# A change to a kernel

A Trainium2 kernel in Tile. Each change is traced through the code before it is run; then its result is given, and at the end why.

## The inputs

From the reference program:

~~~python
D_MODEL = 2048
BATCH = 1
SEQ = 512
DEPTH = 1
NORM_EPS = 1e-6
N_BRANCH = 4
BRANCH_WIDTH = D_MODEL // 2
NUM_BUCKETS = 32
MAX_DISTANCE = 128
A_QK_DIM = 64
A_V_DIM = 2 * A_QK_DIM
A_HEADS = BRANCH_WIDTH // A_V_DIM
A_WIDTH = A_HEADS * A_V_DIM
Q_BLOCK = 128
B_HEAD_DIM = 64
B_HEADS = BRANCH_WIDTH // B_HEAD_DIM
B_KV_HEADS = B_HEADS // 4
B_WIDTH = B_HEADS * B_HEAD_DIM
WINDOW = 128
C_HEAD_DIM = 64
C_HEADS = BRANCH_WIDTH // C_HEAD_DIM
C_WIDTH = C_HEADS * C_HEAD_DIM
C_GROUPS = 2
C_STATE = 128
C_CONV = 4
CHUNK = 128
C_CONV_CH = C_WIDTH + 2 * C_GROUPS * C_STATE
D_WIDTH = BRANCH_WIDTH
D_CONV = 31
IN_SPLITS = (
    2 * A_HEADS * A_QK_DIM, 2 * A_HEADS * A_QK_DIM, A_WIDTH, A_WIDTH,
    B_WIDTH, B_KV_HEADS * B_HEAD_DIM, B_KV_HEADS * B_HEAD_DIM, B_WIDTH,
    C_CONV_CH, C_HEADS, C_WIDTH,
    2 * D_WIDTH, D_WIDTH,
    N_BRANCH * D_MODEL,
)
N_IN = sum(IN_SPLITS)
kernel_name = "hybrid_diffattn_swa_ssd_conformer"
_first_inputs = setup_inputs
~~~

The reference program's inputs, by name, type and shape:

~~~text
x: float32 [1, 512, 2048]
norm_w: float32 [1, 2048]
w_in: float32 [1, 2048, 20496]
diff_lambda: float32 [1, 4, 64]
diff_subln_w: float32 [1, 128]
swa_sinks: float32 [1, 16]
ssd_conv_w: float32 [1, 4, 1536]
ssd_conv_b: float32 [1, 1536]
ssd_dt_bias: float32 [1, 16]
ssd_a_log: float32 [1, 16]
ssd_d: float32 [1, 16]
ssd_norm_w: float32 [1, 1024]
conf_conv_w: float32 [1, 31, 1024]
conf_conv_b: float32 [1, 1024]
conf_ln_w: float32 [1, 1024]
conf_ln_b: float32 [1, 1024]
w_branch: float32 [1, 4, 1024, 2048]
w_out: float32 [1, 2048, 2048]
rel_bias: float32 [32, 24]
final_norm_w: float32 [2048]
~~~

## The kernel

This version passes the check below.

~~~python
import math
from contextlib import ExitStack
import numpy as np
import concourse.bass as bass
import concourse.tile as tile
from concourse import mybir
from concourse._compat import with_exitstack
from concourse.masks import make_identity, make_upper_triangular
F32 = mybir.dt.float32
F32R = mybir.dt.float32r
BF16 = mybir.dt.bfloat16
AF = mybir.ActivationFunctionType
ALU = mybir.AluOpType
AX = mybir.AxisListType
PSUM = bass.MemoryType.PSUM
DRAM = bass.MemoryType.DRAM
P = 128
S = 512
D = 2048
NT = S // P
KT = D // P
BW = 1024
NB = BW // P
EPS = 1e-6
BIG = -1e30
LAM_INIT = 0.8 - 0.6 * math.exp(-0.3 * 0)
AQ, AK, AV, AG = 0, 1024, 2048, 3072
BQ, BK, BV, BG = 4096, 5120, 5376, 5632
CX, CB, CC = 6656, 7680, 7936
CDT, CZ = 8192, 8208
DV, DGT, DG = 9232, 10256, 11280
MG = 12304
GLA = 4
DLAG = 2
PLA = 6
def build_sequence():
    seq = []
    def proj(col):
        for half in range(2):
            seq.append(("p", col, half))
    def gates(br):
        def gate(c):
            proj(MG + br * D + c * P)
        for c in range(GLA):
            gate(c)
        for c in range(KT):
            seq.append(("u", br, c))
            if c + GLA < KT:
                gate(c + GLA)
    for g in range(2):
        proj(CB + g * P)
        proj(CC + g * P)
        for j in range(4):
            proj(CX + (g * 4 + j) * P)
        for j in range(4):
            proj(CZ + (g * 4 + j) * P)
    gates(2)
    for c in range(NB + DLAG):
        if c < NB:
            proj(DV + c * P)
            proj(DGT + c * P)
        if c >= DLAG:
            proj(DG + (c - DLAG) * P)
    gates(3)
    for h in range(8):
        proj(AQ + h * P)
        proj(AK + h * P)
        proj(AV + h * P)
        proj(AG + h * P)
    gates(0)
    for j in range(2):
        proj(BK + j * P)
        proj(BV + j * P)
    for j in range(8):
        proj(BQ + j * P)
        proj(BG + j * P)
    gates(1)
    for eb in range(3):
        for k2 in range(KT // 2):
            seq.append(("o", eb * S, k2 * 2, 2, S))
    for eh in range(2):
        for k4 in range(KT // 4):
            seq.append(("o", 3 * S + eh * 256, k4 * 4, 4, 256))
    return seq
@with_exitstack
def hybrid_trunk(ctx, tc, x, norm_w, w_in, diff_lambda, diff_subln_w, swa_sinks, ssd_conv_w,
                 ssd_conv_b, ssd_dt_bias, ssd_a_log, ssd_d, ssd_norm_w, conf_conv_w, conf_conv_b,
                 conf_ln_w, conf_ln_b, w_branch, w_out, rel_bias, final_norm_w, onehot, ext, out,
                 dbg=None):
    nc = tc.nc
    V, A, G, T = nc.vector, nc.scalar, nc.gpsimd, nc.tensor
    const = ctx.enter_context(tc.tile_pool(name="const", bufs=1))
    hp = ctx.enter_context(tc.tile_pool(name="hp", bufs=4))
    mp = ctx.enter_context(tc.tile_pool(name="mp", bufs=4))
    yp = ctx.enter_context(tc.tile_pool(name="yp", bufs=NB))
    wp = ctx.enter_context(tc.tile_pool(name="wp", bufs=3))
    tp = ctx.enter_context(tc.tile_pool(name="tp", bufs=12))
    sp = ctx.enter_context(tc.tile_pool(name="sp", bufs=4))
    ps = ctx.enter_context(tc.tile_pool(name="ps", bufs=1, space=PSUM))
    dram = ctx.enter_context(tc.tile_pool(name="dram", bufs=1, space=DRAM))
    def acc_tile():
        return ps.tile([P, S], F32, tag="acc", bufs=3, name="acc")
    def tr_tile():
        return ps.tile([P, S], F32, tag="tr", bufs=2, name="tr")
    def s_tile(m):
        return ps.tile([P, S], F32, tag=f"s{m}", name=f"s{m}")
    def o_tile():
        return ps.tile([P, S], F32, tag="o", name="o")
    def tmp(n=S):
        return tp.tile([P, 544], F32, tag="t", name="t")[:, :n]
    def keep(tag):
        return yp.tile([P, S], F32, tag=tag, name="keep_" + tag)
    def split(src, hi, lo):
        A.copy(hi, src)
        V.tensor_tensor(lo, src, hi.bitcast(F32), op=ALU.subtract)
    xt = []
    for t in range(NT):
        xx = mp.tile([P, D], F32, tag="m", name="xt")
        nc.sync.dma_start(xx, x[0, t * P:(t + 1) * P, :])
        xt.append(xx)
    nw4 = keep("yh")
    nc.scalar.dma_start(nw4[:4], bass.AP(norm_w.tensor, norm_w.offset, [[S, 4], [1, S]]))
    ident = const.tile([P, P], F32, name="ident")
    make_identity(nc, ident)
    mhalf = const.tile([P, 8], F32, name="mhalf")
    G.memset(mhalf, -0.5)
    tri = const.tile([P, P], F32, name="tri")
    anti = const.tile([P, P], F32, name="anti")
    ones = const.tile([P, P], F32, name="ones")
    rows = const.tile([P, 3, P], F32, name="rows")
    def pow_rstd(dst, src, n, scale):
        u = sp.tile([P, 8], F32, tag="pw", name="pw")
        V.tensor_scalar(u[:, :n], src, scale, EPS, op0=ALU.mult, op1=ALU.add)
        G.tensor_tensor(dst, u[:, :n], mhalf[:, :n], op=ALU.pow)
    nwb = []
    for r in range(4):
        pt = tr_tile() if r % 2 == 0 else s_tile(r // 2)
        T.matmul(pt, lhsT=ident[:4, r:r + 1].to_broadcast([4, P]), rhs=nw4[:4, :], start=True, stop=True)
        w = keep("yh")
        A.copy(w, pt)
        nwb.append(w)
    hhq = [hp.tile([P, 4, S], F32R, tag="hh", name="hh") for _ in range(4)]
    hlq = [hp.tile([P, 4, S], F32R, tag="hl", name="hl") for _ in range(4)]
    hh = [hhq[k // 4][:, k % 4, :] for k in range(KT)]
    hl = [hlq[k // 4][:, k % 4, :] for k in range(KT)]
    ssq = const.tile([P, NT, 2], F32, name="ssq")
    sst = const.tile([P, NT], F32, name="sst")
    rst = const.tile([P, NT], F32, name="rst")
    banks = [acc_tile, acc_tile, acc_tile, lambda: s_tile(0), lambda: s_tile(1), tr_tile, tr_tile, o_tile]
    for t in range(NT):
        for c in range(2):
            junk = tp.tile([P, 1088], BF16, tag="t", name="junk")[:, :2 * S]
            A.activation(junk, xt[t][:, c * 2 * S:(c + 1) * 2 * S], AF.Square, accum_out=ssq[:, t, c:c + 1])
        V.tensor_tensor(sst[:, t:t + 1], ssq[:, t, 0:1], ssq[:, t, 1:2], op=ALU.add)
        pow_rstd(rst[:, t:t + 1], sst[:, t:t + 1], 1, 1.0 / D)
        dg = tmp(P)
        V.tensor_scalar(dg, ident, rst[:, t:t + 1], None, op0=ALU.mult)
        for c in range(4):
            xw = keep("yl")
            (G if c == 3 else V).tensor_tensor(xw, xt[t][:, c * S:(c + 1) * S], nwb[c], op=ALU.mult)
            pt = banks[(t * 4 + c) % 8]()
            for b in range(4):
                T.matmul(pt[:, b * P:(b + 1) * P], lhsT=xw[:, b * P:(b + 1) * P], rhs=dg, start=True, stop=True)
            ptv = pt.rearrange("p (k r) -> p k r", k=4)
            hi = hhq[c][:, :, t * P:(t + 1) * P]
            A.copy(hi, ptv)
            V.tensor_tensor(hlq[c][:, :, t * P:(t + 1) * P], ptv, hi.bitcast(F32), op=ALU.subtract)
    make_upper_triangular(nc, tri, 1.0, True)
    G.memset(anti, 0.0)
    G.affine_select(anti, anti, [[1, P]], ALU.not_equal, 1.0, base=-(P - 1), channel_multiplier=1)
    G.memset(ones, 1.0)
    def bcast_row(ap, n, name, src=None):
        t = const.tile([P, n], F32, name=name)
        G.dma_start(t, bass.AP(ap.tensor, ap.offset, [[0, P], [1, n]]))
        return t
    VR = [("cb", ssd_conv_b, 12), ("fb", conf_conv_b, 8), ("lw", conf_ln_w, 8),
          ("lb", conf_ln_b, 8), ("sn", ssd_norm_w, 8), ("sl", diff_subln_w, 1), ("cw", ssd_conv_w, 48)]
    base, off = 0, {}
    for nm, ap, n in VR:
        G.dma_start(rows[base:base + n, 0, :], bass.AP(ap.tensor, ap.offset, [[P, n], [1, P]]))
        off[nm] = base
        base += n
    NV = base
    for a in range(2):
        G.dma_start(rows[:124, 1 + a, :],
                    bass.AP(conf_conv_w.tensor, conf_conv_w.offset + a * 124 * P, [[P, 124], [1, P]]))
    cols = const.tile([P, NV + 248], F32, name="cols")
    pt = tr_tile()
    T.transpose(pt[:, :NV], rows[:NV, 0, :], ident[:NV, :NV])
    for a in range(2):
        T.transpose(pt[:, (a + 1) * P:(a + 1) * P + 124], rows[:124, 1 + a, :], ident[:124, :124])
    V.tensor_copy(cols[:, :NV], pt[:, :NV])
    for a in range(2):
        V.tensor_copy(cols[:, NV + a * 124:NV + (a + 1) * 124], pt[:, (a + 1) * P:(a + 1) * P + 124])
    def col(nm, i):
        return cols[:, off[nm] + i:off[nm] + i + 1]
    seq = build_sequence()
    w_in_v = w_in[0].rearrange("(k p) n -> p k n", p=P)
    w_br_v = w_branch[0].rearrange("b (k p) n -> b p k n", p=P)
    w_out_v = w_out[0].rearrange("(k p) n -> p k n", p=P)
    pieces = {}
    last_w = []
    state = {"made": 0, "used": 0}
    def make_piece(i):
        key = seq[i]
        late = False
        if key[0] == "p":
            _, a, b = key
            src, sh = w_in_v[:, b * 8:(b + 1) * 8, a:a + P], [P, 8, P]
        elif key[0] == "u":
            _, a, b = key
            src, sh = w_br_v[a, :, :, b * P:(b + 1) * P], [P, 8, P]
        else:
            _, e0, k0, nk, ne = key
            src, sh = w_out_v[:, k0:k0 + nk, e0:e0 + ne], [P, nk, ne]
            late = e0 == 3 * S + 256
        raw = wp.tile(sh, F32, tag="wr", name="wr")
        nc.sync.dma_start(raw, src)
        if late:
            if not last_w:
                for _ in range(4):
                    last_w.append(mp.tile([P, 2, 4, 256], F32R, tag="m", name="last_w"))
            hi, lo = last_w[key[2] // 4][:, 0], last_w[key[2] // 4][:, 1]
        else:
            hi = wp.tile(sh, F32R, tag="wh", name="wh")
            lo = wp.tile(sh, F32R, tag="wl", name="wl")
        A.copy(hi, raw)
        V.tensor_tensor(lo, raw, hi.bitcast(F32), op=ALU.subtract)
        pieces[i] = (hi, lo)
    def next_piece(key):
        i = state["used"]
        assert seq[i] == key, (seq[i], key)
        state["used"] += 1
        while state["made"] < min(len(seq), i + PLA + 1):
            make_piece(state["made"])
            state["made"] += 1
        return pieces.pop(i)
    def gemm(acc, keys, xs):
        n = 0
        last = len(keys) * 8 - 1
        for key in keys:
            wh, wl = next_piece(key)
            for k in range(8):
                xh, xl = xs[n]
                T.matmul(acc, lhsT=wh[:, k, :], rhs=xh, start=(n == 0), stop=False)
                T.matmul(acc, lhsT=wh[:, k, :], rhs=xl, start=False, stop=False)
                T.matmul(acc, lhsT=wl[:, k, :], rhs=xh, start=False, stop=(n == last))
                n += 1
    hx = list(zip(hh, hl))
    def proj(c):
        acc = acc_tile()
        gemm(acc, [("p", c, 0), ("p", c, 1)], hx)
        return acc
    def silu_of(acc, dst):
        sg = tmp()
        A.activation(sg, acc, AF.Sigmoid)
        V.tensor_tensor(dst, acc, sg, op=ALU.mult)
    merged = [None] * KT
    def gates(br, ys, first):
        sgs = {}
        def gate(c):
            acc = proj(MG + br * D + c * P)
            sg = tmp()
            A.activation(sg, acc, AF.Sigmoid)
            sgs[c] = sg
        for c in range(GLA):
            gate(c)
        for c in range(KT):
            acc = acc_tile()
            gemm(acc, [("u", br, c)], ys)
            if first:
                if c % 4 == 0:
                    merged[c // 4] = mp.tile([P, 4, S], F32, tag="m", name="merged")
                V.tensor_tensor(merged[c // 4][:, c % 4, :], acc, sgs.pop(c), op=ALU.mult)
            else:
                u = tmp()
                V.tensor_tensor(u, acc, sgs.pop(c), op=ALU.mult)
                m = merged[c // 4][:, c % 4, :]
                G.tensor_tensor(m, m, u, op=ALU.add)
            if c + GLA < KT:
                gate(c + GLA)
    def y_pair():
        return (yp.tile([P, S], F32R, tag="yh", name="yh"), yp.tile([P, S], F32R, tag="yl", name="yl"))
    def dump(nm, ys):
        if dbg is not None and nm in dbg:
            for c, (hi, lo) in enumerate(ys):
                t = tmp()
                V.tensor_tensor(t, hi.bitcast(F32), lo.bitcast(F32), op=ALU.add)
                nc.sync.dma_start(dbg[nm][c * P:(c + 1) * P, :], t)
    def row_of_tokens(cols4):
        pt = tr_tile()
        for t in range(NT):
            T.matmul(pt[:, t * P:(t + 1) * P], lhsT=cols4[:, t:t + 1].to_broadcast([P, P]), rhs=ident,
                     start=True, stop=True)
        return pt
    alog = bcast_row(ssd_a_log, 16, "alog")
    dtb = bcast_row(ssd_dt_bias, 16, "dtb")
    drow = bcast_row(ssd_d, 16, "drow")
    neg_a = const.tile([P, 16], F32, name="neg_a")
    dcol = const.tile([P, 8], F32, name="dcol")
    dt = const.tile([P, 4, 16], F32, name="dt")
    acum = const.tile([P, 64], F32, name="acum")
    cdec = const.tile([P, 4, 16], F32, name="cdec")
    sdec = const.tile([P, 4, 16], F32, name="sdec")
    acum_d = dram.tile([64, P], F32, name="acum_d")
    def load_dt():
        raw = tmp(KT * 16).rearrange("p (k c) -> p k c", k=KT)
        G.dma_start(raw, w_in_v[:, :, CDT:CDT + 16])
        w = mp.tile([P, KT, P], F32R, tag="m", name="dtw")
        A.copy(w[:, :, 0:16], raw)
        V.tensor_tensor(w[:, :, 16:32], raw, w[:, :, 0:16].bitcast(F32), op=ALU.subtract)
        A.copy(w[:, :, 32:P].rearrange("p k (c n) -> p k c n", n=16), raw.unsqueeze(2).to_broadcast([P, KT, 6, 16]))
        return w
    def do_dt(w):
        acc = acc_tile()
        for k in range(KT):
            T.matmul(acc, lhsT=w[:, k, :], rhs=hh[k], start=(k == 0), stop=False)
            T.matmul(acc, lhsT=w[:, k, :], rhs=hl[k], start=False, stop=(k == KT - 1))
        draw = tmp()
        V.tensor_copy(draw[:32], acc[:32])
        pt = tr_tile()
        for t in range(NT):
            T.transpose(pt[:, t * 32:(t + 1) * 32], draw[:32, t * P:(t + 1) * P], ident[:32, :32])
        ptv = pt[:, :P].rearrange("p (t c) -> p t c", t=NT)
        lo = tmp(64).rearrange("p (t c) -> p t c", t=NT)
        V.tensor_copy(lo, ptv[:, :, 16:32])
        v = tmp(64).rearrange("p (t c) -> p t c", t=NT)
        V.tensor_tensor(v, ptv[:, :, 0:16], lo, op=ALU.add)
        V.tensor_tensor(v, v, dtb.unsqueeze(1).to_broadcast([P, NT, 16]), op=ALU.add)
        nabs = tmp(64).rearrange("p (t c) -> p t c", t=NT)
        V.tensor_scalar(nabs, v, -1.0, None, op0=ALU.mult)
        V.tensor_tensor(nabs, nabs, v, op=ALU.min)
        u = tmp(64).rearrange("p (t c) -> p t c", t=NT)
        A.activation(u, nabs, AF.Exp)
        den = tmp(64).rearrange("p (t c) -> p t c", t=NT)
        V.tensor_scalar(den, u, 2.0, None, op0=ALU.add)
        V.reciprocal(den, den)
        s1 = u
        V.tensor_tensor(s1, u, den, op=ALU.mult)
        s2 = den
        V.tensor_tensor(s2, s1, s1, op=ALU.mult)
        pl = nabs
        V.tensor_scalar(pl, s2, 2.0 / 17, 2.0 / 15, op0=ALU.mult, op1=ALU.add)
        for n in (13, 11, 9, 7, 5, 3, 1):
            V.tensor_tensor(pl, pl, s2, op=ALU.mult)
            V.tensor_scalar(pl, pl, 2.0 / n, None, op0=ALU.add)
        V.tensor_tensor(pl, pl, s1, op=ALU.mult)
        V.tensor_scalar(v, v, 0.0, None, op0=ALU.max)
        V.tensor_tensor(dt, v, pl, op=ALU.add)
        A.activation(neg_a, alog, AF.Exp)
        V.tensor_scalar(neg_a, neg_a, -1.0, None, op0=ALU.mult)
        da = tmp(64).rearrange("p (t c) -> p t c", t=NT)
        V.tensor_tensor(da, dt, neg_a.unsqueeze(1).to_broadcast([P, NT, 16]), op=ALU.mult)
        daf = da.rearrange("p t c -> p (t c)")
        pt = tr_tile()
        T.matmul(pt[:, 0:64], lhsT=tri, rhs=daf, start=True, stop=True)
        T.matmul(pt[:, 64:128], lhsT=ones, rhs=daf, start=True, stop=True)
        V.tensor_copy(acum, pt[:, 0:64])
        A.activation(cdec.rearrange("p t c -> p (t c)"), pt[:, 64:128], AF.Exp)
        sd = sdec.rearrange("p t c -> p (t c)")
        V.tensor_tensor(sd, pt[:, 64:128], acum, op=ALU.subtract)
        A.activation(sd, sd, AF.Exp)
        pt = tr_tile()
        T.transpose(pt[:64, :P], acum, ident)
        at = tmp(P)
        V.tensor_copy(at[:64], pt[:64, :P])
        G.dma_start(acum_d, at[:64])
        dv = drow.rearrange("p (c h) -> p c h", h=2)
        for hf in range(2):
            V.tensor_copy(dcol[hf * 64:(hf + 1) * 64, :], dv[hf * 64:(hf + 1) * 64, :, hf])
    def conv4(acc, ch, dst):
        pad = tmp(S + 3)
        G.memset(pad[:, 0:3], 0.0)
        A.copy(pad[:, 3:], acc)
        c = tmp()
        V.tensor_scalar(c, pad[:, 0:S], col("cw", ch), col("cb", ch), op0=ALU.mult, op1=ALU.add)
        for j in range(1, 4):
            V.scalar_tensor_tensor(c, pad[:, j:j + S], col("cw", j * 12 + ch), c, op0=ALU.mult, op1=ALU.add)
        sg = tmp()
        A.activation(sg, c, AF.Sigmoid)
        V.tensor_tensor(dst, c, sg, op=ALU.mult)
    ys_c = []
    dtw = load_dt()
    for g in range(2):
        bT, cT = tmp(), tmp()
        conv4(proj(CB + g * P), 8 + g, bT)
        conv4(proj(CC + g * P), 10 + g, cT)
        xT = []
        for j in range(4):
            xj = keep("yh")
            conv4(proj(CX + (g * 4 + j) * P), g * 4 + j, xj)
            xT.append(xj)
        if g == 0:
            do_dt(dtw)
        dtg = dt[:, :, g * 8:(g + 1) * 8]
        xdt = mp.tile([P, NT, S], F32, tag="m", name="xdt")
        xdec = mp.tile([P, NT, S], F32, tag="m", name="xdec")
        for j in range(4):
            pt = tr_tile()
            for t in range(NT):
                T.transpose(pt[:, t * P:(t + 1) * P], xT[j][:, t * P:(t + 1) * P], ident)
            V.tensor_tensor(xdt[:, :, j * P:(j + 1) * P].rearrange("p t (h d) -> p t h d", h=2),
                            pt.rearrange("p (t h d) -> p t h d", t=NT, h=2),
                            dtg[:, :, 2 * j:2 * j + 2].unsqueeze(3).to_broadcast([P, NT, 2, 64]), op=ALU.mult)
        for t in range(NT - 1):
            G.tensor_tensor(xdec[:, t, :].rearrange("p (h d) -> p h d", h=8),
                            xdt[:, t, :].rearrange("p (h d) -> p h d", h=8),
                            sdec[:, t, g * 8:(g + 1) * 8].unsqueeze(2).to_broadcast([P, 8, 64]), op=ALU.mult)
        btok = tmp(3 * P)
        pt = tr_tile()
        for t in range(NT - 1):
            T.transpose(pt[:, t * P:(t + 1) * P], bT[:, t * P:(t + 1) * P], ident)
        A.copy(btok, pt[:, :3 * P])
        prev = [None] * NT
        for t in range(NT - 1):
            st = s_tile(t % 2)
            T.matmul(st, lhsT=btok[:, t * P:(t + 1) * P], rhs=xdec[:, t, :], start=True, stop=True)
            pv = tmp()
            if t == 0:
                V.tensor_copy(pv, st)
            else:
                V.tensor_tensor(pv.rearrange("p (h d) -> p h d", h=8),
                                prev[t].rearrange("p (h d) -> p h d", h=8),
                                cdec[:, t, g * 8:(g + 1) * 8].unsqueeze(2).to_broadcast([P, 8, 64]), op=ALU.mult)
                V.tensor_tensor(pv, pv, st, op=ALU.add)
            prev[t + 1] = pv
        sz = []
        for j in range(4):
            z = keep("yl")
            silu_of(proj(CZ + (g * 4 + j) * P), z)
            sz.append(z)
        for t in range(NT):
            se = mp.tile([P, 2, 8, P], F32, tag="m", name="se")
            row = se[:, 1]
            G.dma_start(row, bass.AP(acum_d.tensor, acum_d.offset + (t * 16 + g * 8) * P,
                                     [[0, P], [P, 8], [1, P]]))
            for h in range(8):
                i = t * 16 + g * 8 + h
                V.tensor_scalar(se[:, 0, h, :], row[:, h, :], acum[:, i:i + 1], 0.0,
                                op0=ALU.subtract, op1=ALU.min)
            A.activation(se[:, 0], se[:, 0], AF.Exp)
            pc = tr_tile()
            T.matmul(pc[:, :P], lhsT=bT[:, t * P:(t + 1) * P], rhs=cT[:, t * P:(t + 1) * P],
                     start=True, stop=True)
            cbm = tmp(P)
            V.tensor_tensor(cbm, pc[:, :P], tri, op=ALU.mult)
            V.tensor_tensor(se[:, 0], se[:, 0], cbm.unsqueeze(1).to_broadcast([P, 8, P]), op=ALU.mult)
            if t > 0:
                A.activation(row, row, AF.Exp)
                G.tensor_tensor(row, row, cT[:, t * P:(t + 1) * P].unsqueeze(1).to_broadcast([P, 8, P]),
                                op=ALU.mult)
            po = o_tile()
            for h in range(8):
                j, hf = h // 2, h % 2
                o = po[hf * 64:(hf + 1) * 64, j * P:(j + 1) * P]
                T.matmul(o, lhsT=xdt[:, t, h * 64:(h + 1) * 64], rhs=se[:, 0, h, :],
                         start=True, stop=(t == 0))
                if t > 0:
                    T.matmul(o, lhsT=prev[t][:, h * 64:(h + 1) * 64], rhs=row[:, h, :],
                             start=False, stop=True)
            for j in range(4):
                xj = xT[j][:, t * P:(t + 1) * P]
                V.scalar_tensor_tensor(xj, xj, dcol[:, g * 4 + j:g * 4 + j + 1], po[:, j * P:(j + 1) * P],
                                       op0=ALU.mult, op1=ALU.add)
        sqs = tmp()
        for j in range(4):
            V.tensor_tensor(xT[j], xT[j], sz[j], op=ALU.mult)
            if j == 0:
                A.activation(sqs, xT[j], AF.Square)
            else:
                sq = tmp()
                A.activation(sq, xT[j], AF.Square)
                G.tensor_tensor(sqs, sqs, sq, op=ALU.add)
        pt = tr_tile()
        for t in range(NT):
            T.matmul(pt[:, t:t + 1], lhsT=sqs[:, t * P:(t + 1) * P], rhs=ones[:, 0:1], start=True, stop=True)
        rs = sp.tile([P, 8], F32, tag="rs", name="rs")
        pow_rstd(rs[:, :4], pt[:, :4], 4, 1.0 / 512)
        rb = row_of_tokens(rs)
        for j in range(4):
            y = tmp()
            V.scalar_tensor_tensor(y, xT[j], col("sn", g * 4 + j), rb, op0=ALU.mult, op1=ALU.mult)
            yh, yl = y_pair()
            split(y, yh, yl)
            ys_c.append((yh, yl))
    dump("c", ys_c)
    gates(2, ys_c, True)
    cv, sgd = [], []
    csum = const.tile([P, S], F32, name="csum")
    for c in range(NB + DLAG):
        if c < NB:
            vacc = proj(DV + c * P)
            gacc = proj(DGT + c * P)
            pad = tmp(S + 30)
            G.memset(pad[:, 0:30], 0.0)
            sg = tmp()
            A.activation(sg, gacc, AF.Sigmoid)
            V.tensor_tensor(pad[:, 30:], vacc, sg, op=ALU.mult)
            y = keep("yl")
            V.tensor_scalar(y, pad[:, 0:S], cols[:, NV + c:NV + c + 1], col("fb", c), op0=ALU.mult, op1=ALU.add)
            for j in range(1, 31):
                V.scalar_tensor_tensor(y, pad[:, j:j + S], cols[:, NV + j * 8 + c:NV + j * 8 + c + 1], y,
                                       op0=ALU.mult, op1=ALU.add)
            if c == 0:
                G.tensor_copy(csum, y)
            else:
                G.tensor_tensor(csum, csum, y, op=ALU.add)
            cv.append(y)
        if c >= DLAG:
            sg = keep("yh")
            silu_of(proj(DG + (c - DLAG) * P), sg)
            sgd.append(sg)
    pm = s_tile(0)
    T.matmul(pm, lhsT=ones, rhs=csum, start=True, stop=True)
    mean = tmp()
    A.activation(mean, pm, AF.Copy, scale=1.0 / BW)
    for c in range(NB):
        (G if c % 3 == 2 else V).tensor_tensor(cv[c], cv[c], mean, op=ALU.subtract)
        if c == 0:
            A.activation(csum, cv[c], AF.Square)
        else:
            sq = tmp()
            A.activation(sq, cv[c], AF.Square)
            V.tensor_tensor(csum, csum, sq, op=ALU.add)
    pt = tr_tile()
    for t in range(NT):
        T.matmul(pt[:, t:t + 1], lhsT=csum[:, t * P:(t + 1) * P], rhs=ones[:, 0:1], start=True, stop=True)
    rs = sp.tile([P, 8], F32, tag="rs", name="rs")
    pow_rstd(rs[:, :4], pt[:, :4], 4, 1.0 / BW)
    rb = row_of_tokens(rs)
    rbs = const.tile([P, S], F32, name="rbs")
    A.copy(rbs, rb)
    ys_d = []
    for c in range(NB):
        u = tmp()
        V.tensor_tensor(u, cv[c], rbs, op=ALU.mult)
        s2 = tmp()
        A.activation(s2, u, AF.Sigmoid, bias=col("lb", c), scale=col("lw", c))
        A.activation(u, u, AF.Identity, bias=col("lb", c), scale=col("lw", c))
        G.tensor_tensor(s2, s2, sgd[c], op=ALU.mult)
        V.tensor_tensor(u, u, s2, op=ALU.mult)
        yh, yl = y_pair()
        split(u, yh, yl)
        ys_d.append((yh, yl))
    dump("d", ys_d)
    gates(3, ys_d, False)
    rel = const.tile([P, 24], F32, name="rel")
    G.dma_start(rel[:32], rel_bias)
    G.dma_start(rel[32:34], ext)
    vec_d = dram.tile([24, 640], F32, name="vec_d")
    for a in range(2):
        n = 512 if a == 0 else 128
        oh = tmp(n)
        G.dma_start(oh[:34], onehot[:, a * 512:a * 512 + n])
        pt = tr_tile()
        T.matmul(pt[:24, :n], lhsT=rel[:34], rhs=oh[:34], start=True, stop=True)
        vb = tmp(n)
        V.tensor_copy(vb[:24], pt[:24, :n])
        G.dma_start(vec_d[:, a * 512:a * 512 + n], vb[:24])
    def reversed_blocks(ap):
        (ps_, pn), (st, _) = ap.ap
        return bass.AP(ap.tensor, ap.offset + st * (P - 1), [[ps_, pn], [st * P, NT], [-st, P]])
    def scaled_queries(acc):
        q = tmp()
        A.activation(q.rearrange("p (t r) -> p t r", t=NT), reversed_blocks(acc), AF.Copy, scale=0.125)
        return q
    def toeplitz(dst, head, start, n):
        G.dma_start(dst, bass.AP(vec_d.tensor, vec_d.offset + head * 640 + start, [[1, P], [1, n]]))
    dl = const.tile([P, 256], F32, name="dl")
    G.dma_start(dl, bass.AP(diff_lambda.tensor, diff_lambda.offset, [[0, P], [1, 256]]))
    dlv = dl.rearrange("p (m a d) -> p m a d", m=2, a=2)
    lp = const.tile([P, 2, 64], F32, name="lp")
    V.tensor_tensor(lp, dlv[:, :, 0, :], dlv[:, :, 1, :], op=ALU.mult)
    l2 = const.tile([P, 2], F32, name="l2")
    V.tensor_reduce(l2, lp, axis=AX.X, op=ALU.add)
    A.activation(l2, l2, AF.Exp)
    nlam = const.tile([P, 1], F32, name="nlam")
    V.tensor_tensor(nlam, l2[:, 1:2], l2[:, 0:1], op=ALU.subtract)
    V.tensor_scalar(nlam, nlam, -LAM_INIT, None, op0=ALU.add)
    slw = const.tile([P, 1], F32, name="slw")
    V.tensor_scalar(slw, col("sl", 0), 1.0 - LAM_INIT, None, op0=ALU.mult)
    ys_a = []
    for h in range(8):
        tb = tmp()
        toeplitz(tb, h, 0, S)
        kT, vT, vtok = tmp(), tmp(), tmp()
        qT = scaled_queries(proj(AQ + h * P))
        A.copy(kT, proj(AK + h * P))
        A.copy(vT, proj(AV + h * P))
        sg = keep("yl")
        silu_of(proj(AG + h * P), sg)
        pt = tr_tile()
        for t in range(NT):
            T.transpose(pt[:, t * P:(t + 1) * P], vT[:, t * P:(t + 1) * P], ident)
        A.copy(vtok, pt)
        po = o_tile()
        ss = sp.tile([P, 8], F32, tag="ss", name="ss")
        for i in range(NT):
            n = (i + 1) * P
            mx = sp.tile([P, 2], F32, tag="mx", name="mx")
            sm = sp.tile([P, 2], F32, tag="sm", name="sm")
            pr = []
            for m in range(2):
                pm = s_tile(m)
                T.matmul(pm[:, :n], lhsT=qT[m * 64:(m + 1) * 64, i * P:(i + 1) * P],
                         rhs=kT[m * 64:(m + 1) * 64, :n], start=True, stop=True)
                p = tmp()
                V.tensor_tensor_reduce(p[:, :n], pm[:, :n], tb[:, (3 - i) * P:(3 - i) * P + n], 1.0, -3e38,
                                       ALU.add, ALU.max, mx[:, m:m + 1])
                pr.append(p)
            V.tensor_scalar(mx, mx, -1.0, None, op0=ALU.mult)
            for m in range(2):
                A.activation(pr[m][:, :n], pr[m][:, :n], AF.Exp, bias=mx[:, m:m + 1],
                             accum_out=sm[:, m:m + 1])
            V.reciprocal(sm, sm)
            V.tensor_tensor(sm[:, 1:2], sm[:, 1:2], nlam, op=ALU.mult)
            V.tensor_scalar(pr[1][:, :n], pr[1][:, :n], sm[:, 1:2], None, op0=ALU.mult)
            V.scalar_tensor_tensor(pr[0][:, :n], pr[0][:, :n], sm[:, 0:1], pr[1][:, :n],
                                   op0=ALU.mult, op1=ALU.add)
            pt = tr_tile()
            for b in range(i + 1):
                T.transpose(pt[:, b * P:(b + 1) * P], pr[0][:, b * P:(b + 1) * P], ident)
            aT = tmp()
            A.copy(aT[:, :n], pt[:, :n])
            for b in range(i + 1):
                T.matmul(po[:, i * P:(i + 1) * P], lhsT=aT[:, b * P:(b + 1) * P],
                         rhs=vtok[:, b * P:(b + 1) * P], start=(b == 0), stop=(b == i))
        on = tmp()
        for i in range(NT):
            A.activation(on[:, i * P:(i + 1) * P], po[:, i * P:(i + 1) * P], AF.Square,
                         accum_out=ss[:, i:i + 1])
        rs = sp.tile([P, 8], F32, tag="rs", name="rs")
        pow_rstd(rs[:, :4], ss[:, :4], 4, 1.0 / P)
        V.tensor_tensor(on.rearrange("p (t e) -> p t e", t=NT), po.rearrange("p (t e) -> p t e", t=NT),
                        rs[:, :4].unsqueeze(2).to_broadcast([P, NT, P]), op=ALU.mult)
        pt = tr_tile()
        for t in range(NT):
            T.matmul(pt[:, t * P:(t + 1) * P], lhsT=on[:, t * P:(t + 1) * P], rhs=anti, start=True, stop=True)
        y = tmp()
        V.scalar_tensor_tensor(y, pt, slw, sg, op0=ALU.mult, op1=ALU.mult)
        yh, yl = y_pair()
        split(y, yh, yl)
        ys_a.append((yh, yl))
    dump("a", ys_a)
    gates(0, ys_a, False)
    sink = bcast_row(swa_sinks, 16, "sink")
    kd, vt = [], []
    for j in range(2):
        kacc = proj(BK + j * P)
        for m in range(2):
            kk = keep("yh")
            A.copy(kk[0:64], kacc[m * 64:(m + 1) * 64])
            V.tensor_copy(kk[64:128], kacc[m * 64:(m + 1) * 64])
            kd.append(kk)
        vT = tmp()
        A.copy(vT, proj(BV + j * P))
        pt = tr_tile()
        for t in range(NT):
            T.transpose(pt[:, t * P:(t + 1) * P], vT[:, t * P:(t + 1) * P], ident)
        vk = keep("yh")
        A.copy(vk, pt)
        vt.append(vk)
    ys_b = []
    for j in range(8):
        tb = tmp()
        for m in range(2):
            toeplitz(tb[:, m * 256:(m + 1) * 256], 8 + 2 * j + m, 256, 256)
        qT = scaled_queries(proj(BQ + j * P))
        sg = keep("yl")
        silu_of(proj(BG + j * P), sg)
        kv = j // 2
        kk, vk, vo = kd[kv], vt[kv // 2], (kv % 2) * 64
        po = o_tile()
        for n in range(NT):
            nb = 1 if n == 0 else 2
            nk = nb * P
            k0 = (n + 1 - nb) * P
            mx = sp.tile([P, 2], F32, tag="mx", name="mx")
            sm = sp.tile([P, 2], F32, tag="sm", name="sm")
            es = sp.tile([P, 2], F32, tag="es", name="es")
            p = tmp()
            for m in range(2):
                pm = s_tile(m)
                T.matmul(pm[:, :nk], lhsT=qT[m * 64:(m + 1) * 64, n * P:(n + 1) * P],
                         rhs=kk[m * 64:(m + 1) * 64, k0:k0 + nk], start=True, stop=True)
                V.tensor_tensor_reduce(p[:, m * 256:m * 256 + nk], pm[:, :nk],
                                       tb[:, (m + 1) * 256 - nk:(m + 1) * 256], 1.0, -3e38,
                                       ALU.add, ALU.max, mx[:, m:m + 1])
            V.tensor_tensor(mx, mx, sink[:, 2 * j:2 * j + 2], op=ALU.max)
            V.tensor_tensor(es, sink[:, 2 * j:2 * j + 2], mx, op=ALU.subtract)
            V.tensor_scalar(mx, mx, -1.0, None, op0=ALU.mult)
            for m in range(2):
                pp = p[:, m * 256:m * 256 + nk]
                A.activation(pp, pp, AF.Exp, bias=mx[:, m:m + 1], accum_out=sm[:, m:m + 1])
            A.activation(es, es, AF.Exp)
            V.tensor_tensor(sm, sm, es, op=ALU.add)
            V.reciprocal(sm, sm)
            for m in range(2):
                pp = p[:, m * 256:m * 256 + nk]
                V.tensor_scalar(pp, pp, sm[:, m:m + 1], None, op0=ALU.mult)
            pt = tr_tile()
            for m in range(2):
                for b in range(nb):
                    T.matmul(pt[:, (m * nb + b) * P:(m * nb + b + 1) * P],
                             lhsT=p[:, m * 256 + b * P:m * 256 + (b + 1) * P], rhs=anti, start=True, stop=True)
            pT = tmp()
            A.copy(pT[:, :2 * nk], pt[:, :2 * nk])
            for m in range(2):
                for b in range(nb):
                    kb = k0 // P + b
                    T.matmul(po[m * 64:(m + 1) * 64, n * P:(n + 1) * P],
                             lhsT=vk[:, kb * P + vo:kb * P + vo + 64],
                             rhs=pT[:, (m * nb + b) * P:(m * nb + b + 1) * P],
                             start=(b == 0), stop=(b == nb - 1))
        y = tmp()
        V.tensor_tensor(y, po, sg, op=ALU.mult)
        yh, yl = y_pair()
        split(y, yh, yl)
        ys_b.append((yh, yl))
    dump("b", ys_b)
    gates(1, ys_b, False)
    fw = []
    for eb in range(4):
        f = tmp()
        G.dma_start(f, bass.AP(final_norm_w.tensor, final_norm_w.offset + eb * S, [[0, P], [1, S]]))
        fw.append(f)
    mq = []
    for q in range(4):
        mq.append((hp.tile([P, 4, S], F32R, tag="hh", name="mh"), hp.tile([P, 4, S], F32R, tag="hl", name="ml")))
    for c in range(KT):
        split(merged[c // 4][:, c % 4, :], mq[c // 4][0][:, c % 4, :], mq[c // 4][1][:, c % 4, :])
    fs = const.tile([P, NT, 5], F32, name="fs")
    res = {}
    def out_mms(acc, k, t, wh, wl):
        mh = mq[k // 4][0][:, k % 4, t * P:(t + 1) * P]
        ml = mq[k // 4][1][:, k % 4, t * P:(t + 1) * P]
        T.matmul(acc, lhsT=mh, rhs=wh, start=(k == 0), stop=False)
        T.matmul(acc, lhsT=mh, rhs=wl, start=False, stop=False)
        T.matmul(acc, lhsT=ml, rhs=wh, start=False, stop=(k == KT - 1))
    def out_block(acc, t, eb, e1, n, i):
        r = res[t, eb][:, e1:e1 + n]
        V.tensor_tensor(r, r, acc, op=ALU.add)
        j = tmp(n)
        A.activation(j, r, AF.Square, accum_out=fs[:, t, i:i + 1])
        G.tensor_tensor(r, r, fw[eb][:, e1:e1 + n], op=ALU.mult)
    for eb in range(4):
        for t in range(NT):
            r = keep("yh" if t < 2 else "yl")
            nc.scalar.dma_start(r, x[0, t * P:(t + 1) * P, eb * S:(eb + 1) * S])
            res[t, eb] = r
    for eb in range(3):
        accs = [banks[(eb % 2) * 4 + t]() for t in range(NT)]
        for k2 in range(KT // 2):
            wh, wl = next_piece(("o", eb * S, k2 * 2, 2, S))
            for b in range(2):
                for t in range(NT):
                    out_mms(accs[t], k2 * 2 + b, t, wh[:, b, :], wl[:, b, :])
        for t in range(NT):
            out_block(accs[t], t, eb, 0, S, eb)
    accs = [banks[4 + t]() for t in range(NT)]
    for k4 in range(KT // 4):
        wh, wl = next_piece(("o", 3 * S, k4 * 4, 4, 256))
        for b in range(4):
            for t in range(NT):
                out_mms(accs[t][:, :256], k4 * 4 + b, t, wh[:, b, :], wl[:, b, :])
    for t in range(NT):
        out_block(accs[t][:, :256], t, 3, 0, 256, 3)
    ws = [next_piece(("o", 3 * S + 256, k4 * 4, 4, 256)) for k4 in range(KT // 4)]
    for t in range(NT):
        acc = banks[t]()
        for k in range(KT):
            out_mms(acc[:, :256], k, t, ws[k // 4][0][:, k % 4, :], ws[k // 4][1][:, k % 4, :])
        out_block(acc[:, :256], t, 3, 256, 256, 4)
        fq = sp.tile([P, 1], F32, tag="fq", name="fq")
        fr = sp.tile([P, 1], F32, tag="fr", name="fr")
        V.tensor_reduce(fq, fs[:, t, :], axis=AX.X, op=ALU.add)
        pow_rstd(fr, fq, 1, 1.0 / D)
        for eb in range(4):
            r = res[t, eb]
            if eb % 2 == 0:
                A.activation(r, r, AF.Copy, scale=fr)
            else:
                V.tensor_scalar(r, r, fr, None, op0=ALU.mult)
            (nc.sync if eb % 2 else nc.scalar).dma_start(out[0, t * P:(t + 1) * P, eb * S:(eb + 1) * S], r)
_INS = ["x", "norm_w", "w_in", "diff_lambda", "diff_subln_w", "swa_sinks", "ssd_conv_w", "ssd_conv_b",
        "ssd_dt_bias", "ssd_a_log", "ssd_d", "ssd_norm_w", "conf_conv_w", "conf_conv_b", "conf_ln_w",
        "conf_ln_b", "w_branch", "w_out", "rel_bias", "final_norm_w"]
_OUTS = [((1, 512, 2048), "float32")]
def shape_constants():
    buckets, exact, far = 32, 16, 128
    oh = np.zeros((34, 640), np.float32)
    for v in range(640):
        d = 511 - v
        if d < 0:
            oh[32, v] = 1.0
            continue
        if d < exact:
            b = d
        else:
            b = min(exact + int(math.log(d / exact) / math.log(far / exact) * (buckets - exact)), buckets - 1)
        oh[b, v] = 1.0
        if d >= 128:
            oh[33, v] = 1.0
    ext = np.zeros((2, 24), np.float32)
    ext[0, :] = BIG
    ext[1, 8:] = BIG
    return {"onehot": oh, "ext": ext}
def kernel(**inputs):
    import concourse.bacc as _bacc
    from concourse.bass_utils import run_bass_kernel_spmd as _run
    nc = _bacc.Bacc("TRN2", target_bir_lowering=False, num_devices=1)
    arrays, args = {}, []
    given = {n: np.ascontiguousarray(inputs[n]) for n in _INS}
    given.update(shape_constants())
    for name, a in given.items():
        arrays[f"in_{name}_dram"] = a
        args.append(nc.dram_tensor(f"in_{name}_dram", a.shape, mybir.dt.from_np(a.dtype), kind="ExternalInput").ap())
    for i, (shape, dtype) in enumerate(_OUTS):
        dt = mybir.dt.from_np(np.dtype(dtype))
        args.append(nc.dram_tensor(f"out_{i}_dram", shape, dt, kind="ExternalOutput").ap())
    with tile.TileContext(nc) as tc:
        hybrid_trunk(tc, *args)
    r = _run(nc, [arrays], core_ids=[0])
    return r.results[0]["out_0_dram"]
~~~

## The check

Each version is built for the chip and then run in the instruction-level simulator with its race detector on. The run must end, and the outputs must be finite and agree with the reference within bounds. A version can fail by a data race, a semaphore race, a deadlock, NaN or inf, wrong values, a read of memory that it has not written, or a refusal by the build. The simulator fills memory that was never written with NaN and refuses most reads of bytes that still belong to an earlier tile. Tile gives a tile its slot at its first write; tiles of one tag take their slots in the order in which the code first writes them, while other ready work may be reordered; a deadlock over slots is found when the kernel is built. The race detector takes semaphore waits and drains, with what follows from them, as order. Queue order serves between TensorE's matmuls and transposes, except in the row-tile case below; on another engine it does not order a compute instruction's write after an earlier compute instruction's read, whatever the distance. It also counts as data races, when nothing orders them, two engines on one PSUM bank and 32-partition quadrant, reads included; two matmuls from different row tiles of one tiling mode into one bank and quadrant; and two Pool instructions in which different Q7 cores both read or both write the same 16 partitions, the cores being counted from each operand's start partition. A wait on an engine's compute instruction covers its earlier compute instructions. Most reads of SBUF or PSUM bytes last written under another tensor's name are refused, padding included.

## Change 1, to the kernel above

~~~diff
--- before.py
+++ after.py
@@ -63,9 +63,11 @@
             proj(DG + (c - DLAG) * P)
     gates(3)
     for h in range(8):
+        if h % 4 == 0:
+            for k2 in range(KT // 2):
+                seq.append(("v", AV + h * P, k2 * 2, 2, S))
         proj(AQ + h * P)
         proj(AK + h * P)
-        proj(AV + h * P)
         proj(AG + h * P)
     gates(0)
     for j in range(2):
@@ -94,7 +96,7 @@
     mp = ctx.enter_context(tc.tile_pool(name="mp", bufs=4))
     yp = ctx.enter_context(tc.tile_pool(name="yp", bufs=NB))
     wp = ctx.enter_context(tc.tile_pool(name="wp", bufs=3))
-    tp = ctx.enter_context(tc.tile_pool(name="tp", bufs=12))
+    tp = ctx.enter_context(tc.tile_pool(name="tp", bufs=9))
     sp = ctx.enter_context(tc.tile_pool(name="sp", bufs=4))
     ps = ctx.enter_context(tc.tile_pool(name="ps", bufs=1, space=PSUM))
     dram = ctx.enter_context(tc.tile_pool(name="dram", bufs=1, space=DRAM))
@@ -110,6 +112,8 @@
         return tp.tile([P, 544], F32, tag="t", name="t")[:, :n]
     def keep(tag):
         return yp.tile([P, S], F32, tag=tag, name="keep_" + tag)
+    def hold(dt=F32):
+        return tp.tile([P, S], dt, tag="hd", bufs=6, name="hd")
     def split(src, hi, lo):
         A.copy(hi, src)
         V.tensor_tensor(lo, src, hi.bitcast(F32), op=ALU.subtract)
@@ -127,7 +131,7 @@
     tri = const.tile([P, P], F32, name="tri")
     anti = const.tile([P, P], F32, name="anti")
     ones = const.tile([P, P], F32, name="ones")
-    rows = const.tile([P, 3, P], F32, name="rows")
+    rows = tmp(3 * P).rearrange("p (a b) -> p a b", a=3)
     def pow_rstd(dst, src, n, scale):
         u = sp.tile([P, 8], F32, tag="pw", name="pw")
         V.tensor_scalar(u[:, :n], src, scale, EPS, op0=ALU.mult, op1=ALU.add)
@@ -212,8 +216,8 @@
             src, sh = w_br_v[a, :, :, b * P:(b + 1) * P], [P, 8, P]
         else:
             _, e0, k0, nk, ne = key
-            src, sh = w_out_v[:, k0:k0 + nk, e0:e0 + ne], [P, nk, ne]
-            late = e0 == 3 * S + 256
+            src, sh = (w_in_v if key[0] == "v" else w_out_v)[:, k0:k0 + nk, e0:e0 + ne], [P, nk, ne]
+            late = key[0] == "o" and e0 == 3 * S + 256
         raw = wp.tile(sh, F32, tag="wr", name="wr")
         nc.sync.dma_start(raw, src)
         if late:
@@ -260,7 +264,7 @@
         sgs = {}
         def gate(c):
             acc = proj(MG + br * D + c * P)
-            sg = tmp()
+            sg = hold()
             A.activation(sg, acc, AF.Sigmoid)
             sgs[c] = sg
         for c in range(GLA):
@@ -486,7 +490,7 @@
     dump("c", ys_c)
     gates(2, ys_c, True)
     cv, sgd = [], []
-    csum = const.tile([P, S], F32, name="csum")
+    csum = hold()
     for c in range(NB + DLAG):
         if c < NB:
             vacc = proj(DV + c * P)
@@ -528,7 +532,7 @@
     rs = sp.tile([P, 8], F32, tag="rs", name="rs")
     pow_rstd(rs[:, :4], pt[:, :4], 4, 1.0 / BW)
     rb = row_of_tokens(rs)
-    rbs = const.tile([P, S], F32, name="rbs")
+    rbs = hold()
     A.copy(rbs, rb)
     ys_d = []
     for c in range(NB):
@@ -560,16 +564,38 @@
     def reversed_blocks(ap):
         (ps_, pn), (st, _) = ap.ap
         return bass.AP(ap.tensor, ap.offset + st * (P - 1), [[ps_, pn], [st * P, NT], [-st, P]])
-    def scaled_queries(acc):
-        q = tmp()
-        A.activation(q.rearrange("p (t r) -> p t r", t=NT), reversed_blocks(acc), AF.Copy, scale=0.125)
-        return q
+    def halves(m):
+        return slice(m * 64, (m + 1) * 64), slice((1 - m) * 64, (2 - m) * 64)
+    def queries(acc, at):
+        qs = []
+        for m in range(2):
+            own, other = halves(at[m])
+            q = tmp()
+            A.activation(q[own].rearrange("p (t r) -> p t r", t=NT), reversed_blocks(acc[halves(m)[0]]),
+                         AF.Copy, scale=0.125)
+            t = hold(F32R)
+            A.copy(t[own], q[own])
+            V.tensor_tensor(t[other], q[own], t[own].bitcast(F32), op=ALU.subtract)
+            qs.append(t)
+        return qs
+    def keys(acc, kk, klo):
+        k = tmp()
+        A.copy(k, acc)
+        for m in range(2):
+            own, other = halves(m)
+            A.copy(kk[m][own], k[own])
+            G.tensor_scalar(kk[m][other], k[own], 1.0, None, op0=ALU.mult)
+            V.tensor_tensor(klo[own], k[own], kk[m][own].bitcast(F32), op=ALU.subtract)
+    def scores(dst, qs, at, i, kk, klo, k0, n):
+        own = halves(at)[0]
+        T.matmul(dst[:, :n], lhsT=qs[:, i * P:(i + 1) * P], rhs=kk[:, k0:k0 + n], start=True, stop=False)
+        T.matmul(dst[:, :n], lhsT=qs[own, i * P:(i + 1) * P], rhs=klo[own, k0:k0 + n], start=False, stop=True)
     def toeplitz(dst, head, start, n):
         G.dma_start(dst, bass.AP(vec_d.tensor, vec_d.offset + head * 640 + start, [[1, P], [1, n]]))
-    dl = const.tile([P, 256], F32, name="dl")
+    dl = tmp(256)
     G.dma_start(dl, bass.AP(diff_lambda.tensor, diff_lambda.offset, [[0, P], [1, 256]]))
     dlv = dl.rearrange("p (m a d) -> p m a d", m=2, a=2)
-    lp = const.tile([P, 2, 64], F32, name="lp")
+    lp = tmp(128).rearrange("p (m d) -> p m d", m=2)
     V.tensor_tensor(lp, dlv[:, :, 0, :], dlv[:, :, 1, :], op=ALU.mult)
     l2 = const.tile([P, 2], F32, name="l2")
     V.tensor_reduce(l2, lp, axis=AX.X, op=ALU.add)
@@ -581,18 +607,32 @@
     V.tensor_scalar(slw, col("sl", 0), 1.0 - LAM_INIT, None, op0=ALU.mult)
     ys_a = []
     for h in range(8):
-        tb = tmp()
+        tb = tp.tile([P, S], F32, tag="tb", bufs=2, name="tb")
         toeplitz(tb, h, 0, S)
-        kT, vT, vtok = tmp(), tmp(), tmp()
-        qT = scaled_queries(proj(AQ + h * P))
-        A.copy(kT, proj(AK + h * P))
-        A.copy(vT, proj(AV + h * P))
+        if h % 4 == 0:
+            accs = [banks[t]() for t in (0, 1, 2, 5)]
+            for k2 in range(KT // 2):
+                wh, wl = next_piece(("v", AV + h * P, k2 * 2, 2, S))
+                for b in range(2):
+                    k = k2 * 2 + b
+                    for t in range(NT):
+                        xh, xl = (hx[k][i][:, t * P:(t + 1) * P] for i in range(2))
+                        T.matmul(accs[t], lhsT=xh, rhs=wh[:, b, :], start=(k == 0), stop=False)
+                        T.matmul(accs[t], lhsT=xh, rhs=wl[:, b, :], start=False, stop=False)
+                        T.matmul(accs[t], lhsT=xl, rhs=wh[:, b, :], start=False, stop=(k == KT - 1))
+            vtok = []
+            for t in range(NT):
+                vv = keep("yh")
+                if t % 2 == 0:
+                    A.copy(vv, accs[t])
+                else:
+                    V.tensor_copy(vv, accs[t])
+                vtok.append(vv)
+        qs = queries(proj(AQ + h * P), (0, 1))
+        kk, klo = [hold(F32R), hold(F32R)], hold(F32R)
+        keys(proj(AK + h * P), kk, klo)
         sg = keep("yl")
         silu_of(proj(AG + h * P), sg)
-        pt = tr_tile()
-        for t in range(NT):
-            T.transpose(pt[:, t * P:(t + 1) * P], vT[:, t * P:(t + 1) * P], ident)
-        A.copy(vtok, pt)
         po = o_tile()
         ss = sp.tile([P, 8], F32, tag="ss", name="ss")
         for i in range(NT):
@@ -602,8 +642,7 @@
             pr = []
             for m in range(2):
                 pm = s_tile(m)
-                T.matmul(pm[:, :n], lhsT=qT[m * 64:(m + 1) * 64, i * P:(i + 1) * P],
-                         rhs=kT[m * 64:(m + 1) * 64, :n], start=True, stop=True)
+                scores(pm, qs[m], m, i, kk[m], klo, 0, max(n, 256))
                 p = tmp()
                 V.tensor_tensor_reduce(p[:, :n], pm[:, :n], tb[:, (3 - i) * P:(3 - i) * P + n], 1.0, -3e38,
                                        ALU.add, ALU.max, mx[:, m:m + 1])
@@ -624,7 +663,7 @@
             A.copy(aT[:, :n], pt[:, :n])
             for b in range(i + 1):
                 T.matmul(po[:, i * P:(i + 1) * P], lhsT=aT[:, b * P:(b + 1) * P],
-                         rhs=vtok[:, b * P:(b + 1) * P], start=(b == 0), stop=(b == i))
+                         rhs=vtok[b][:, (h % 4) * P:(h % 4 + 1) * P], start=(b == 0), stop=(b == i))
         on = tmp()
         for i in range(NT):
             A.activation(on[:, i * P:(i + 1) * P], po[:, i * P:(i + 1) * P], AF.Square,
@@ -646,12 +685,9 @@
     sink = bcast_row(swa_sinks, 16, "sink")
     kd, vt = [], []
     for j in range(2):
-        kacc = proj(BK + j * P)
-        for m in range(2):
-            kk = keep("yh")
-            A.copy(kk[0:64], kacc[m * 64:(m + 1) * 64])
-            V.tensor_copy(kk[64:128], kacc[m * 64:(m + 1) * 64])
-            kd.append(kk)
+        kk, klo = [yp.tile([P, S], F32R, tag="yh", name="kk") for _ in range(2)], hold(F32R)
+        keys(proj(BK + j * P), kk, klo)
+        kd += [(kk[m], klo) for m in range(2)]
         vT = tmp()
         A.copy(vT, proj(BV + j * P))
         pt = tr_tile()
@@ -662,14 +698,15 @@
         vt.append(vk)
     ys_b = []
     for j in range(8):
-        tb = tmp()
+        tb = tp.tile([P, S], F32, tag="tb", bufs=2, name="tb")
         for m in range(2):
             toeplitz(tb[:, m * 256:(m + 1) * 256], 8 + 2 * j + m, 256, 256)
-        qT = scaled_queries(proj(BQ + j * P))
+        kv = j // 2
+        at = kv % 2
+        qs = queries(proj(BQ + j * P), (at, at))
         sg = keep("yl")
         silu_of(proj(BG + j * P), sg)
-        kv = j // 2
-        kk, vk, vo = kd[kv], vt[kv // 2], (kv % 2) * 64
+        (kk, klo), vk, vo = kd[kv], vt[kv // 2], at * 64
         po = o_tile()
         for n in range(NT):
             nb = 1 if n == 0 else 2
@@ -681,8 +718,7 @@
             p = tmp()
             for m in range(2):
                 pm = s_tile(m)
-                T.matmul(pm[:, :nk], lhsT=qT[m * 64:(m + 1) * 64, n * P:(n + 1) * P],
-                         rhs=kk[m * 64:(m + 1) * 64, k0:k0 + nk], start=True, stop=True)
+                scores(pm, qs[m], at, n, kk, klo, min(k0, 256), 256)
                 V.tensor_tensor_reduce(p[:, m * 256:m * 256 + nk], pm[:, :nk],
                                        tb[:, (m + 1) * 256 - nk:(m + 1) * 256], 1.0, -3e38,
                                        ALU.add, ALU.max, mx[:, m:m + 1])
~~~

### Trace

1. The diff in order.
- `build_sequence`: a "v" run of 8 pieces at h = 0 and 4 replaces `proj(AV + h * P)`.
- Pool `tp`: tag "t" goes from 12 to 9 slots; new tag "hd" has 6 slots of 2048 B.
- `rows`: moves from const to a tag "t" tile.
- `make_piece`: a "v" key reads `w_in_v`, shape [P,2,512].
- Gate sigmoids, `csum` and `rbs` move to "hd"; `dl` and `lp` move to "t".
- New `queries`, `keys` and `scores` in split F32R form.
- Heads A: `tb` goes to its own 2-slot tag; V is computed for four heads at once into four `keep("yh")` tiles; scores take two matmuls over at least 256 columns.
- Heads B: `kk` is F32R on "yh", `klo` on "hd"; same score form.

2. Space, in bytes per partition. Before: hp 65536, mp 32768, yp 32768, wp 36864, tp 12*2176 = 26112, sp 8 tags*4*32 = 1024, total 195072. Const with 32 B padding: ident 512, mhalf 32, tri/anti/ones 1536, rows 1536, ssq/sst/rst 96, cols 1376, three 16-wide rows 192, neg_a 64, dcol 32, dt/acum/cdec/sdec 1024, csum and rbs 4096, rel 96, dl 1024, lp 512, l2/nlam/slw 96, sink 64, fs 96, total 12384. Sum 207456. The change adds 12288 ("hd") and 4096 ("tb"), removes 3*2176 = 6528 and const 1536+4096+1024+512 = 7168, so +2688, giving 210144. The Trainium skill's SBUF page gives about 208 KiB usable. It fits with about 2,700 to spare.

3. `rows` on tag "t". Does a tile created early hold or lose its slot? The slot is given at first write, the `G.dma_start(rows[base:...])` after the norm phase. NV = 12+8+8+8+8+1+48 = 93 rows are written and `rows[:NV, 0, :]` is read; the other planes write and read 124. All reads are transposes before `cols`. Closed.

4. Weight pieces "v". Key `("v", AV + h*P, k2*2, 2, S)` is built and requested with the same fields. h = 0 reads columns 2048..2559, h = 4 reads 2560..3071, which is the whole V range. Size 2*512*4 = 4096 B equals the tag's size. `late` now requires "o". The order v, AQ, AK, AG matches the body, so the assertion holds.

5. Nine "t" slots. In `do_dt`, bT, cT, v, nabs, u, den and da are live, seven. In the state part, bT, cT, btok, three prev and a temporary are seven. Later, `fw` takes four plus a temporary. In A, the two `pr`, aT and a few more remain below nine. Closed.

6. "hd" slots. Gates hold four and reuse one after each pop: `sgs.pop(c)` is read before `gate(c + GLA)`. D holds csum and rbs. Head A takes two queries, two kk and klo, five; the next head's queries wait only on readers in the previous head. In B two klo stay and queries take two at a time, leaving two slots. Closed.

7. Score arithmetic. For m = 0, `t[own]` is q hi on 0:64 and `t[other]` q lo on 64:128; kk[0] has k hi on both halves, as both the A copy and the G write round the same k to F32R. The first matmul gives (qhi+qlo)*khi over 128 rows; the second gives qhi*klo over `own`. Only lo*lo is absent. In B, kd[kv] = (kk[kv%2], klo) and at = kv%2, so klo[own] belongs to that head. Window start: n = 0,1 use 0, n = 2 uses 128, n = 3 uses min(256,256); width 256 stays within 512. For n = 0, only the first 128 columns are read. Each tile's two halves are written before reading. The values are right.

8. Score PSUM. Both matmuls write one `s{m}` tile, `start=True` then `stop=True`. The second has K = 64, but the first is full-height. For m = 0 and 1 the banks differ. GpSimd in `keys` reads `k`, an SBUF tile, so it has no PSUM operand.

9. V accumulators. `banks[t]` for 0,1,2,5 takes three acc and one tr. Each is copied out before a later acc is first needed by `proj(AQ...)`. `vtok[b][:, (h % 4) * P:...]` has tokens b*128.. on partitions and this head's 128 columns. Layout agrees.

10. Where do the four `vv = keep("yh")` live? Tag "yh" has `bufs=NB`, 8. `y_pair()` also takes one "yh" per head, and every `ys_a` hi tile is read until `gates(0, ys_a, False)`, after all heads. Count:
- h = 0: ys_d tiles are released by gates(3); vtok takes 4; after y_pair, 5.
- h = 1, 2, 3: 6, 7, 8. Full, and still possible.
- h = 4: the old vtok is last read by head 3, so its 4 slots go to the new vtok. Live: ys_a 0..3 plus 4, which is 8.
- h = 4, end: `yh, yl = y_pair(); split(y, yh, yl)` needs a ninth.

11. Can one of the eight be released first? ys_a 0..3 are released in gates(0), whose matmuls also need head 4's own pair. The new vtok is released only after head 7's `rhs=vtok[b]` matmuls. So `A.copy(hi, src)` of head 4 waits on head 7.

12. Could reordering let heads 5 to 7 run ahead? Head 4's yl is first written by a subtraction that reads `hi.bitcast(F32)`, so it waits on yh4. Head 5's `sg = keep("yl")` follows yl4 on the same tag, and first writes keep code order, so sg5 waits. Head 5's `y = tmp()` is first written from sg5, so it waits. Head 6's `q`, `k` and `p` are tag "t" tiles after y5, so they wait too, and head 7's scores and value matmuls behind them. The cycle is yh4 -> vtok release -> head 7 -> tag "t" order -> y5 -> sg5 -> yl4 -> yh4. It depends on no timing.

13. Contrast with C, g = 1: xT 4 plus ys_c 4 also fill the tag, but xT[0] is last read by the y computed just before its pair, so a slot comes free. Head 4 of A has no such reader.

14. Weighing. Space, key order, score algebra and window indices close. The ninth "yh" tile at head 4 has no slot on any order, and the slot cycle appears when the kernel is built. The forecast is a deadlock over slots before any value is produced.

Verdict before the run: it deadlocks (chance of passing: 3 in 100).

### Result

The version deadlocked.

~~~text
DeadlockException: Deadlock detected!
Tile yh_9627 (needed by I-9629, InstTensorCopy from kernel.py::118) is waiting for a slot of tag 'yh' (without tag= or offset=, a tile's tag is its name) of pool 'yp' (bufs=8); all of that tag's slots are held by keep_yh_9284, keep_yh_9286, keep_yh_9288, keep_yh_9290, yh_8011, yh_8352, yh_8693, yh_9034.
Tile tb_12492 (needed by I-12493, InstDMACopy from kernel.py::594) is waiting for a slot of tag 'tb' (without tag= or offset=, a tile's tag is its name) of pool 'tp' (bufs=2); all of that tag's slots are held by tb_10313, tb_9972.
Tile acc_10118 (needed by I-10125, InstMatmult from kernel.py::249) is waiting for a slot of tag 'acc' (without tag= or offset=, a tile's tag is its name) of pool 'ps' (bufs=3); all of that tag's slots are held by acc_10048, acc_9777, acc_9974.
Tile wh_10007 (needed by I-10009, InstTensorCopy from kernel.py::231) is waiting for a slot of tag 'wh' (without tag= or offset=, a tile's tag is its name) of pool 'wp' (bufs=3); all of that tag's slots are held by wh_9780, wh_9810, wh_9977.
Tile wr_10119 (needed by I-10120, InstDMACopy from kernel.py::222) is waiting for a slot of tag 'wr' (without tag= or offset=, a tile's tag is its name) of pool 'wp' (bufs=3); all of that tag's slots are held by wr_10005, wr_10049, wr_10079.
If the tiles on a line above must be live at the same time, raise bufs= for their tag or give some of them another tag.
  line 857, in kernel: with tile.TileContext(nc) as tc:
~~~

## Trying a fix

Steps 10 to 12 found this fault. yh_9627 is head 4's ninth "yh" tile; keep_yh_9284 to keep_yh_9290 are the second `vtok`, and yh_8011 to yh_9034 are heads 0 to 3. The repair moves `vtok` to tag "t", since three more "yh" slots exceed the spare bytes, about 2,700.

~~~diff
--- before.py
+++ after.py
@@ -623,5 +623,5 @@
             vtok = []
             for t in range(NT):
-                vv = keep("yh")
+                vv = tmp()
                 if t % 2 == 0:
                     A.copy(vv, accs[t])
~~~

Branch A now puts only its eight hi tiles on "yh". Tag "t" holds four `vtok` tiles, leaving five slots for `pr`, `aT`, `on` and short temporaries, about three at once; space stays 210144. In B, head 6 fills "yh" too, but head 7's scores and value matmuls can run before `y`, freeing `kk` and `vk`. The risks left are the hidden ones: the full-height and 64-row score matmuls in one bank, and the cross-partition Pool write. Chance of passing: 73 in 100.

The patched version passed the check.

The run confirms that "yh" no longer runs short and that five remaining "t" slots suffice beside four `vtok` tiles; the patched version was not run on a chip. The score matmuls and the Pool write named as risks passed the check too. In B the tag is in fact full at head 5, with six hi tiles, one `kk` and one `vk`; head 6's hi tile is the ninth, and it waits for head 7's last read of `kk`. The patch cures the fault and keeps the shared V product; it gives up room on tag "t" through branch A.

## Why change 1 failed

The deciding rule is the stated one: a tile takes its slot at its first write, tiles of one tag are first written in code order, and a slot comes back only after the last use. Before the change each head's `vtok` was a `tmp()` tile on tag "t", last read by that head's own value matmuls, so in branch A "yh" collected only the hi tiles of `ys_a`, eight at most.

On a chip. The build stops while the instructions are being ordered, so no program exists and nothing reaches a chip.

The trace in hindsight. The cause was reached. Step 10 decided it with its count at head 4; steps 11 and 12 rule out an early release.

Step 5 is false in "v, nabs, u, den and da are live, seven": `s1`, `s2` and `pl` reuse `u`, `den` and `nabs`, and `da` is first written after their last reads, so the peak there is bT, cT, v, nabs, u and den, six. Its closing phrase "a few more remain below nine" was an estimate.

The message names no "t" or "hd" shortage. The patched version's pass settles the checker's view of space, the nine "t" slots, even with four of them held by V, and the split scores. The trace named no second fault, and the run showed none.

To carry over. When tiles that were per head become tiles shared by several heads on a tag that also collects per-head results, count the tag's live slots at each head, including the first head of the second group, and find each shared tile's last reader.
